# Activation-table warm-up on ScalarE and the point in the expert loop where the normalised token copies are made

A Trainium2 kernel in Tile, reviewed for correctness before it was run.

## The reference

~~~python
import jax, jax.numpy as jnp
from jax import lax
import numpy as np
D_MODEL = 1024
BATCH = 1
SEQ = 256
DEPTH = 2
GRID_W = 64
CTX_LEN = 256
HEAD_DIM = 64
N_HEADS_A = 8
N_KV_A = 2
N_HEADS_B = 8
N_KV_B = 2
BRANCH_WIDTH = 512
CONV_K = 3
WINDOW = 128
Q_BLOCK = 128
N_BRANCH = 3
N_EXPERTS = 16
EXPERT_HIDDEN = 1024
CAPACITY_FACTOR = 2
ROPE_BASE = 10000.0
EPS = 1e-6
NEG_INF = -1e30
KV_A = N_KV_A * HEAD_DIM
KV_B = N_KV_B * HEAD_DIM
KV_END = 2 * KV_A + 2 * KV_B
OFF_QA = KV_END
OFF_QB = OFF_QA + N_HEADS_A * HEAD_DIM
OFF_CONV = OFF_QB + N_HEADS_B * HEAD_DIM
OFF_GATE = OFF_CONV + 3 * BRANCH_WIDTH
PROJ_WIDTH = OFF_GATE + N_BRANCH * D_MODEL
kernel_name = "hybrid_parallel_gqa_window_shortconv_ecmoe_dit"
def rmsnorm(x, g):
    x32 = x.astype(jnp.float32)
    y = x32 * lax.rsqrt(jnp.mean(x32 * x32, axis=-1, keepdims=True) + EPS)
    return (y * g.astype(jnp.float32)).astype(x.dtype)
def modulate(h, shift, scale):
    return h * (1 + scale) + shift
def rope_tables(n):
    rows = n // GRID_W
    row = jnp.repeat(jnp.arange(rows, dtype=jnp.float32), GRID_W)
    col = jnp.tile(jnp.arange(GRID_W, dtype=jnp.float32), rows)
    n_freq = HEAD_DIM // 4
    inv = ROPE_BASE ** (-jnp.arange(n_freq, dtype=jnp.float32) / n_freq)
    ang = jnp.concatenate([row[:, None] * inv, col[:, None] * inv], axis=-1)
    return jnp.cos(ang), jnp.sin(ang)
def apply_rope(x, cos, sin):
    half = HEAD_DIM // 2
    c = cos[None, :, None, :].astype(x.dtype)
    s = sin[None, :, None, :].astype(x.dtype)
    x1, x2 = x[..., :half], x[..., half:]
    return jnp.concatenate([x1 * c - x2 * s, x2 * c + x1 * s], axis=-1)
def q_heads(p_q, qg, n_heads, n_kv, rope):
    B, n, _ = p_q.shape
    q = rmsnorm(p_q.reshape(B, n, n_heads, HEAD_DIM), qg)
    if rope is not None:
        q = apply_rope(q, *rope)
    return q.reshape(B, n, n_kv, n_heads // n_kv, HEAD_DIM)
def kv_heads(p_kv, kg_a, kg_b, rope):
    B, n, _ = p_kv.shape
    ka, va, kb, vb = jnp.split(p_kv, [KV_A, 2 * KV_A, 2 * KV_A + KV_B], axis=-1)
    ka = rmsnorm(ka.reshape(B, n, N_KV_A, HEAD_DIM), kg_a)
    kb = rmsnorm(kb.reshape(B, n, N_KV_B, HEAD_DIM), kg_b)
    va = va.reshape(B, n, N_KV_A, HEAD_DIM)
    vb = vb.reshape(B, n, N_KV_B, HEAD_DIM)
    if rope is not None:
        ka = apply_rope(ka, *rope)
        kb = apply_rope(kb, *rope)
    return ka, va, kb, vb
def attend(q, k, v, mask, sink):
    s = jnp.einsum('bqkgd,bskd->bkgqs', q, k, preferred_element_type=jnp.float32) * (HEAD_DIM ** -0.5)
    if mask is not None:
        s = jnp.where(mask, s, NEG_INF)
    if sink is not None:
        sk = jnp.broadcast_to(sink.astype(jnp.float32)[None, :, :, None, None], s.shape[:-1] + (1,))
        p = jax.nn.softmax(jnp.concatenate([s, sk], axis=-1), axis=-1)[..., :-1]
    else:
        p = jax.nn.softmax(s, axis=-1)
    return jnp.einsum('bkgqs,bskd->bqkgd', p.astype(v.dtype), v)
def to_blocks(q):
    B, n, KV, G, d = q.shape
    return q.reshape(B, n // Q_BLOCK, Q_BLOCK, KV, G, d).transpose(1, 0, 2, 3, 4, 5)
def from_blocks(o, n):
    nblk, B, qb, KV, G, d = o.shape
    return o.transpose(1, 0, 2, 3, 4, 5).reshape(B, n, KV * G * d)
def global_attention(q, k_lat, v_lat, k_ctx, v_ctx):
    k = jnp.concatenate([k_lat, k_ctx], axis=1)
    v = jnp.concatenate([v_lat, v_ctx], axis=1)
    o = lax.map(lambda qb: attend(qb, k, v, None, None), to_blocks(q))
    return from_blocks(o, q.shape[1])
def window_attention(q, k_lat, v_lat, k_ctx, v_ctx, sink):
    n = q.shape[1]
    nblk = n // Q_BLOCK
    pad = ((0, 0), (WINDOW, WINDOW), (0, 0), (0, 0))
    k_pad = jnp.pad(k_lat, pad)
    v_pad = jnp.pad(v_lat, pad)
    span = Q_BLOCK + 2 * WINDOW
    ctx_mask = jnp.ones((Q_BLOCK, k_ctx.shape[1]), dtype=bool)
    def block(args):
        i, qb = args
        start = i * Q_BLOCK
        kb = lax.dynamic_slice_in_dim(k_pad, start, span, axis=1)
        vb = lax.dynamic_slice_in_dim(v_pad, start, span, axis=1)
        qpos = start + jnp.arange(Q_BLOCK)
        kpos = start - WINDOW + jnp.arange(span)
        local = (jnp.abs(qpos[:, None] - kpos[None, :]) <= WINDOW) & (kpos >= 0)[None, :] & (kpos < n)[None, :]
        mask = jnp.concatenate([local, ctx_mask], axis=1)
        return attend(qb, jnp.concatenate([kb, k_ctx], axis=1), jnp.concatenate([vb, v_ctx], axis=1), mask, sink)
    o = lax.map(block, (jnp.arange(nblk), to_blocks(q)))
    return from_blocks(o, n)
def short_conv(p_conv, w):
    b_gate, c_gate, x_in = jnp.split(p_conv, 3, axis=-1)
    u = c_gate * x_in
    n = u.shape[1]
    up = jnp.pad(u, ((0, 0), (CONV_K // 2, CONV_K // 2), (0, 0)))
    conv = sum(w[j] * up[:, j:j + n] for j in range(CONV_K))
    return b_gate * conv
def merge_branches(o_a, o_b, o_c, gate_logits, w_branch, w_out):
    g_a, g_b, g_c = jnp.split(jax.nn.sigmoid(gate_logits), 3, axis=-1)
    merged = g_a * (o_a @ w_branch[0]) + g_b * (o_b @ w_branch[1]) + g_c * (o_c @ w_branch[2])
    return merged @ w_out
def latent_mixer(p, ctx_kv, rope, qg_a, kg_a, qg_b, kg_b, sink, conv_w, w_branch, w_out):
    ka, va, kb, vb = kv_heads(p[..., :KV_END], kg_a, kg_b, rope)
    ka_c, va_c, kb_c, vb_c = ctx_kv
    qa = q_heads(p[..., OFF_QA:OFF_QB], qg_a, N_HEADS_A, N_KV_A, rope)
    qb = q_heads(p[..., OFF_QB:OFF_CONV], qg_b, N_HEADS_B, N_KV_B, rope)
    o_a = global_attention(qa, ka, va, ka_c, va_c)
    o_b = window_attention(qb, kb, vb, kb_c, vb_c, sink.reshape(N_KV_B, N_HEADS_B // N_KV_B))
    o_c = short_conv(p[..., OFF_CONV:OFF_GATE], conv_w)
    return merge_branches(o_a, o_b, o_c, p[..., OFF_GATE:], w_branch, w_out)
def context_mixer(pc, ctx_kv, qg_a, qg_b, sink, conv_w, w_branch, w_out):
    B, L, _ = pc.shape
    ka_c, va_c, kb_c, vb_c = ctx_kv
    qa = q_heads(pc[..., OFF_QA:OFF_QB], qg_a, N_HEADS_A, N_KV_A, None)
    qb = q_heads(pc[..., OFF_QB:OFF_CONV], qg_b, N_HEADS_B, N_KV_B, None)
    o_a = attend(qa, ka_c, va_c, None, None).reshape(B, L, -1)
    o_b = attend(qb, kb_c, vb_c, None, sink.reshape(N_KV_B, N_HEADS_B // N_KV_B)).reshape(B, L, -1)
    o_c = short_conv(pc[..., OFF_CONV:OFF_GATE], conv_w)
    return merge_branches(o_a, o_b, o_c, pc[..., OFF_GATE:], w_branch, w_out)
def expert_choice_ffn(h, w_router, w_g, w_u, w_d):
    B, n, D = h.shape
    cap = CAPACITY_FACTOR * n // N_EXPERTS
    logits = jnp.einsum('bnd,de->ben', h, w_router, preferred_element_type=jnp.float32)
    aff = jax.nn.softmax(logits, axis=1)
    gate, idx = lax.top_k(aff, cap)
    bi = jnp.arange(B)[:, None, None]
    xs = h[bi, idx]
    a = jnp.einsum('becd,edf->becf', xs, w_g)
    u = jnp.einsum('becd,edf->becf', xs, w_u)
    y = jnp.einsum('becf,efd->becd', jax.nn.silu(a) * u, w_d)
    return jnp.zeros_like(h).at[bi, idx].add(y * gate[..., None].astype(y.dtype))
def setup_inputs(seed: int = 0) -> dict:
    key = jax.random.key(seed)
    ks = jax.random.split(key, 22)
    D = D_MODEL
    def nrm(k, shape, scale):
        return jax.random.normal(k, shape, jnp.float32) * scale
    return {
        "x": nrm(ks[0], (BATCH, SEQ, D), 1.0),
        "c": nrm(ks[1], (BATCH, D), 1.0),
        "ctx": nrm(ks[2], (BATCH, CTX_LEN, D), 1.0),
        "c_ctx": nrm(ks[3], (D,), 1.0),
        "w_ada": nrm(ks[4], (DEPTH, D, 6 * D), 0.5 * D ** -0.5),
        "b_ada": nrm(ks[5], (DEPTH, 6 * D), 0.02),
        "g_mix": 1.0 + nrm(ks[6], (DEPTH, D), 0.02),
        "g_ffn": 1.0 + nrm(ks[7], (DEPTH, D), 0.02),
        "w_in": nrm(ks[8], (DEPTH, D, PROJ_WIDTH), D ** -0.5),
        "qg_a": 1.0 + nrm(ks[9], (DEPTH, HEAD_DIM), 0.02),
        "kg_a": 1.0 + nrm(ks[10], (DEPTH, HEAD_DIM), 0.02),
        "qg_b": 1.0 + nrm(ks[11], (DEPTH, HEAD_DIM), 0.02),
        "kg_b": 1.0 + nrm(ks[12], (DEPTH, HEAD_DIM), 0.02),
        "sink_b": nrm(ks[13], (DEPTH, N_HEADS_B), 0.5),
        "conv_w": nrm(ks[14], (DEPTH, CONV_K, BRANCH_WIDTH), CONV_K ** -0.5),
        "w_branch": nrm(ks[15], (DEPTH, N_BRANCH, BRANCH_WIDTH, D), BRANCH_WIDTH ** -0.5),
        "w_out": nrm(ks[16], (DEPTH, D, D), D ** -0.5),
        "w_router": nrm(ks[17], (DEPTH, D, N_EXPERTS), D ** -0.5),
        "w_e_gate": nrm(ks[18], (DEPTH, N_EXPERTS, D, EXPERT_HIDDEN), D ** -0.5),
        "w_e_up": nrm(ks[19], (DEPTH, N_EXPERTS, D, EXPERT_HIDDEN), D ** -0.5),
        "w_e_down": nrm(ks[20], (DEPTH, N_EXPERTS, EXPERT_HIDDEN, D), EXPERT_HIDDEN ** -0.5),
    }
def reference(x, c, ctx, c_ctx, w_ada, b_ada, g_mix, g_ffn, w_in, qg_a, kg_a, qg_b, kg_b, sink_b,
              conv_w, w_branch, w_out, w_router, w_e_gate, w_e_up, w_e_down):
    n = x.shape[1]
    rope = rope_tables(n)
    silu_c = jax.nn.silu(c)
    silu_cc = jax.nn.silu(c_ctx)
    xc = ctx
    for l in range(DEPTH):
        last = l == DEPTH - 1
        mod = silu_c @ w_ada[l] + b_ada[l]
        sh1, sc1, gt1, sh2, sc2, gt2 = [m[:, None, :] for m in jnp.split(mod, 6, axis=-1)]
        modc = silu_cc @ w_ada[l] + b_ada[l]
        shc1, scc1, gtc1, shc2, scc2, gtc2 = jnp.split(modc, 6)
        hc = modulate(rmsnorm(xc, g_mix[l]), shc1, scc1)
        pc = hc @ (w_in[l][:, :KV_END] if last else w_in[l])
        ctx_kv = kv_heads(pc[..., :KV_END], kg_a[l], kg_b[l], None)
        h = modulate(rmsnorm(x, g_mix[l]), sh1, sc1)
        p = h @ w_in[l]
        x = x + gt1 * latent_mixer(p, ctx_kv, rope, qg_a[l], kg_a[l], qg_b[l], kg_b[l], sink_b[l],
                                   conv_w[l], w_branch[l], w_out[l])
        h2 = modulate(rmsnorm(x, g_ffn[l]), sh2, sc2)
        x = x + gt2 * expert_choice_ffn(h2, w_router[l], w_e_gate[l], w_e_up[l], w_e_down[l])
        if not last:
            xc = xc + gtc1 * context_mixer(pc, ctx_kv, qg_a[l], qg_b[l], sink_b[l], conv_w[l],
                                           w_branch[l], w_out[l])
            hc2 = modulate(rmsnorm(xc, g_ffn[l]), shc2, scc2)
            xc = xc + gtc2 * expert_choice_ffn(hc2, w_router[l], w_e_gate[l], w_e_up[l], w_e_down[l])
    return x
_drawn_inputs = setup_inputs
def setup_inputs(seed=0):
    import zlib
    import numpy as np
    out = dict(_drawn_inputs(seed))
    spreads = {}
    factors = {'ctx': 2.706,
     'g_mix': 4.532,
     'g_ffn': 6.314,
     'qg_a': 22.165,
     'kg_a': 23.655,
     'qg_b': 27.698,
     'kg_b': 31.77,
     'sink_b': 8.0}
    for name, (base, spread) in spreads.items():
        noise = np.random.default_rng([zlib.crc32(name.encode()), seed]).standard_normal(out[name].shape)
        drawn = base * np.exp(spread * noise) if base else spread * noise
        out[name] = __import__('jax').numpy.asarray(drawn.astype(out[name].dtype))
    for name, factor in factors.items():
        out[name] = (out[name] * factor).astype(out[name].dtype)
    return out
~~~

## The kernel before

This version passed the check below.

Parts that the change does not touch are left out, as marked.

~~~python
from collections import deque
from contextlib import ExitStack
import concourse.bass as bass
import concourse.tile as tile
from concourse import mybir
from concourse._compat import with_exitstack
F32 = mybir.dt.float32
F32R = mybir.dt.float32r
I32 = mybir.dt.int32
AF = mybir.ActivationFunctionType
OP = mybir.AluOpType
AX = mybir.AxisListType
PSUM = bass.MemoryType.PSUM
D = 1024
SEQ = 256
DEPTH = 2
HD = 64
NH = 8
BW = 512
WINDOW = 128
NE = 16
HID = 1024
CAP = 32
EPS = 1e-6
NEG = -1e30
SLOTS = 21
TMP = 4
FILL = [1.5, 0.7]
ADA_AT = {(0, 8 + i): [a] for i, a in enumerate([(0, 6), (0, 7), (0, 8), (0, 9), (0, 4), (0, 5)])}
# ... lines 30 to 32 left out
LIMIT = [(8, 2, 13, 14, 10), (8, 6, 16, 17, 17)]
class Arena:
# ... lines 35 to 41 left out
    def take(self, shape, dtype, name):
        i = self.free.popleft()
        return i, self.extra.get(i, self.pool).tile(shape, dtype, name=f"s{i}", tag=f"slot{i}")
# ... lines 45 to 71 left out
def hybrid_kernel(ctx, tc, x, c, cx, c_ctx, w_ada, b_ada, g_mix, g_ffn, w_in, qg_a, kg_a, qg_b, kg_b, sink_b,
                  conv_w, w_branch, w_out, w_router, w_e_gate, w_e_up, w_e_down, rope, out):
    nc = tc.nc
    PE, ACT, DVE, POOL = nc.tensor, nc.scalar, nc.vector, nc.gpsimd
    const = ctx.enter_context(tc.tile_pool(name="const", bufs=1))
    big = ctx.enter_context(tc.tile_pool(name="big", bufs=1))
    psum = ctx.enter_context(tc.tile_pool(name="psum", bufs=1, space=PSUM))
    ar = Arena(nc, big, SLOTS)
    def pmm(shape, name="mm"):
        return psum.tile(shape, F32, name=name, tag="mm", bufs=4)
    def ptp(shape, name="tp"):
        return psum.tile(shape, F32, name=name, tag="tp", bufs=1)
    def ppo(shape, name="po"):
        return psum.tile(shape, F32, name=name, tag="po", bufs=1)
    def pss(shape, name="ps"):
        return psum.tile(shape, F32, name=name, tag="ps", bufs=1)
# ... lines 88 to 94 left out
    epool = early.enter_context(tc.tile_pool(name="early", bufs=1))
    vst = epool.tile([128, 128], F32, name="vst")
    cst = epool.tile([40, 128], F32, name="cst")
# ... lines 98 to 103 left out
    wst = epool.tile([24, 256], F32, name="wst")
# ... lines 105 to 190 left out
    ip = epool.tile([128, 128], I32, name="ip")
    POOL.iota(ip, pattern=[[1, 128]], base=0, channel_multiplier=-1)
    ident = const.tile([128, 128], F32, name="ident")
    DVE.tensor_scalar(ident, ip, 0.0, None, op0=OP.is_equal)
    mask = const.tile([128, 2, 128], F32, name="mask")
    DVE.tensor_scalar(mask[:, 0], ip, 0.0, NEG, op0=OP.is_gt, op1=OP.mult)
    DVE.tensor_scalar(mask[:, 1], ip, 0.0, NEG, op0=OP.is_lt, op1=OP.mult)
    slots = const.tile([128, CAP], F32, name="slots")
    POOL.iota(slots, pattern=[[1, CAP]], base=1, channel_multiplier=0, allow_small_or_imprecise_dtypes=True)
    sel2 = const.tile([128, 32], F32, name="sel2")
    DVE.tensor_reduce(out=sel2, in_=ident.rearrange("p (j c) -> p c j", j=4), axis=AX.X, op=OP.add)
    sels = [sel2[:, s:s + 1].to_broadcast([128, 128]) for s in range(2)]
    magic = const.tile([128, 1], I32, name="magic")
    DVE.memset(magic, 0x5F3759E0)
    sact = const.tile([128, 8, 32], F32, name="sact")
    DVE.memset(sact, 0.0)
    wr = const.tile([128, 8, 32], F32, name="wr")
    DVE.memset(wr, 0.0)
    ropet = const.tile([128, 2, 2, HD], F32, name="ropet")
    gq = const.tile([128, 4, HD], F32, name="gq")
    nsink = const.tile([128, NH], F32, name="nsink")
    mod = const.tile([128, DEPTH, 4, 2, 8], F32, name="mod")
    stat = const.tile([128, 8, 32], F32, name="stat")
    nst = const.tile([128, 4, 4], F32, name="nst")
    junk = const.tile([128, 512], mybir.dt.bfloat16, name="junk")
    bw = const.tile([128, 2, NE], F32, name="bw")
    bwc = const.tile([32, 2], F32, name="bwc")
    vt = const.tile([128, 112], F32, name="vt")
    ct = const.tile([128, 40], F32, name="ct")
# ... lines 220 to 225 left out
    wt = const.tile([128, 24, 2], F32, name="wt")
# ... lines 227 to 230 left out
    th = epool.tile([128, 16], F32, name="th")
# ... lines 232 to 236 left out
    def rsqrt(o, v, n):
        t = stat[:, 7, 0:n]
        u = stat[:, 6, 0:n].bitcast(I32)
        y = stat[:, 5, 0:n]
        DVE.tensor_scalar(u, v.bitcast(I32), 1, -1, op0=OP.arith_shift_right, op1=OP.bitwise_xor)
        DVE.tensor_tensor(out=y.bitcast(I32), in0=u, in1=magic.to_broadcast([128, n]), op=OP.add)
# ... lines 243 to 248 left out
    def ada_a(l, cc, alloc=pmm, keep=None):
# ... lines 250 to 254 left out
        rows = keep or const.tile([128, 512], F32, name="rows", tag="rows", bufs=1)
        ACT.activation(rows, ps, AF.Copy)
        rows_of[l, cc] = rows
        for i in range(2):
            ar.done((("ada", l, cc), i))
    def gt_tile(l, kind):
        if (l, kind) not in gtt:
            n = 2 if l == 0 else 1
            if n == 2:
                gtt[l, kind] = ar.take([128, 2, D], F32, "gt")
            else:
                if "gtx" not in gtt:
                    i, t = ar.take([128, 2, D], F32, "gtx")
                    gtt["gtx"] = [i, t, 0]
                i, t, k = gtt["gtx"]
# ... lines 270 to 307 left out
    def ada_q(q, rows, ps):
# ... lines 309 to 316 left out
        for kind, o, r in parts:
            ACT.activation(r, o, AF.Copy)
            o = o[:, 0:4].rearrange("p (b s) -> p b s", b=2)
            for b in range(2):
# ... lines 321 to 327 left out
    def square(src, t, h):
        ACT.activation(junk, src(t)[:, 512 * h:512 * h + 512], AF.Square, scale=D ** -0.5,
                       accum_out=nst[:, h, t:t + 1])
    def inverse(a, b):
        DVE.scalar_tensor_tensor(nst[:, 2, a:b], nst[:, 0, a:b], EPS, nst[:, 1, a:b], op0=OP.add, op1=OP.add)
        rsqrt(nst[:, 3, a:b], nst[:, 2, a:b], b - a)
    def norm(src, dst, tiles):
        inverse(tiles[0], tiles[-1] + 1)
        for h in range(2):
            hs_ = slice(512 * h, 512 * h + 512)
            for t in tiles:
                if t % 2:
                    ACT.activation(dst(t)[:, hs_], src(t)[:, hs_], AF.Copy, scale=nst[:, 3, t:t + 1])
                else:
                    DVE.tensor_scalar(dst(t)[:, hs_], src(t)[:, hs_], nst[:, 3, t:t + 1], None, op0=OP.mult)
    def modulated(y, tiles, l, k, kd, o, alloc):
        ps = alloc([128, 512], "yT")
        for t in tiles:
            PE.transpose(ps[:, 128 * t:128 * t + 128], y(t)[:, 128 * k:128 * k + 128], ident)
        if 0 in tiles:
            ACT.activation(o[:, 0:256], ps[:, 0:256], AF.Identity, scale=mod[:, l, kd + 1, 0, k:k + 1],
                           bias=mod[:, l, kd, 0, k:k + 1])
        if 2 in tiles:
            DVE.tensor_scalar(o[:, 256:512], ps[:, 256:512], mod[:, l, kd + 1, 1, k:k + 1],
                              mod[:, l, kd, 1, k:k + 1], op0=OP.mult, op1=OP.add)
# ... lines 353 to 372 left out
    def mixer(l, last):
        cur[0] = l
        NTOK = 256 if last else 512
        tiles = [0, 1] if last else [0, 1, 2, 3]
        mix = ExitStack()
        pool = mix.enter_context(tc.tile_pool(name=f"mix{l}", bufs=1))
        def tmp(name="tmp"):
            return pool.tile([128, 512], F32, name=name, tag="tmp", bufs=TMP)
# ... lines 381 to 386 left out
        def split_one():
            if not pieces:
                return
            key, kk, over = pieces.popleft()
            w = ar.get(key)
            hi = pool.tile([128, 512], F32R, name="wh", tag="wh", bufs=4)
            lo = pool.tile([128, 512], F32R, name="wl", tag="wl", bufs=4)
            ACT.activation(hi, w[:, kk, :], AF.Copy)
            DVE.tensor_tensor(out=lo, in0=w[:, kk, :], in1=hi.bitcast(F32), op=OP.subtract)
            split_q.append((hi, lo))
            if over:
                ar.done(key)
        def piece():
            while len(split_q) < 4 and pieces:
                split_one()
            return split_q.popleft()
# ... lines 403 to 409 left out
        def take_pair(name, n):
            if n == 512:
                a, b = ar.take([128, 4, n], F32R, name + "h"), ar.take([128, 4, n], F32R, name + "l")
                return [a[0], b[0]], a[1], b[1]
            i, t = ar.take([128, 2, 4, n], F32R, name)
            return [i], t[:, 0], t[:, 1]
        def split_to(hi, lo, src):
            ACT.activation(hi, src, AF.Copy)
            DVE.tensor_tensor(out=lo, in0=src, in1=hi.bitcast(F32), op=OP.subtract)
        identr = pool.tile([128, 128], F32R, name="identr")
        DVE.tensor_copy(identr, ident)
        gcs = pool.tile([128, 2, 2, 4, HD], F32, name="gcs")
# ... lines 422 to 424 left out
        else:
            xt, cxt = xs["x"][1], xs["c"][1]
            iy, yt = ar.take([128, 2, D], F32, "yx")
        src = lambda t: (xt if t < 2 else cxt)[:, t % 2, :]
        dst = lambda t: (yt if t < 2 else cxt)[:, t % 2, :]
# ... lines 430 to 439 left out
        for part in range(4):
            hs.append(ar.take([128, 8, 256] if last else [128, 4, 512], F32R, f"h{part}"))
        def hpart(i, k, a, b):
            if last:
# ... lines 444 to 458 left out
        if l == 0:
            kv_ps.update({t: pmm([128, 512], "pt") for t in range(4)})
            for q in range(4):
# ... lines 462 to 464 left out
                for st in range(2):
                    if q == 0 and st == 1:
                        cxt = ar.get("c0")
                        first_norm([2, 3])
                    for k in range(2 * q, 2 * q + 2):
                        h_block(k, (ptp, ppo)[k % 2], [st])
                        if q < 2 and st == 0:
                            split_one()
            ar.done("x0")
            ar.done("c0")
        else:
# ... lines 476 to 479 left out
            for a in ada_at.get((0, "end"), ()):
                ada_a(*a, pss)
                ada_b(*a)
            ar.give(iy)
            ar.give(xs.pop("c")[0])
            kv_ps.update({t: pmm([128, 512], "pt") for t in range(4)})
# ... lines 486 to 516 left out
        for i in range(4):
            q.dma_start(out=wr[:, 2 * i:2 * i + 2, 0:NE],
                        in_=w_router[l, 256 * i:256 * i + 256].rearrange("(p k) e -> p k e", k=2))
        for t in range(2):
# ... lines 521 to 528 left out
        ar.limit(LIMIT[l][1])
        ikT = [ar.take([128, 4, 512], F32R, f"k{i}") for i in range(2)]
        iv = ar.take([128, 2048], F32, "v")
        kT, v = [a[1] for a in ikT], iv[1][:, 0:1024].rearrange("p (t f) -> p t f", t=4)
        P = iv[1][:, 1024:2048].rearrange("p (a k) -> p a k", a=2)
        iraw = [ar.take([128, 4, 512], F32, f"raw{b}") for b in range(2)]
        def evac_kv(t, ps):
            raw = iraw[0][1]
            ACT.activation(raw[:, t, :], ps, AF.Copy)
        def prep_kv():
            raw = iraw[0][1]
            ss = stat[:, 3, 0:16]
            rk = raw.rearrange("p t (b c) -> p t b c", b=2)
            for t in range(4):
# ... lines 543 to 549 left out
            DVE.tensor_scalar(ss, ss, 1.0 / HD, EPS, op0=OP.mult, op1=OP.add)
            r = stat[:, 4, 0:16]
            rsqrt(r, ss, 16)
            yield
            for t in range(4):
# ... lines 555 to 577 left out
                t3 = [pool.tile([128, 512], F32R, name="t3", tag="tmp", bufs=TMP) for _ in range(2)]
                t4 = [a.rearrange("p (g u d) -> p g u d", u=2, d=HD) for a in t3]
                ACT.activation(t4[0], twice, AF.Copy)
                DVE.tensor_tensor(out=t4[1], in0=twice, in1=t4[0].bitcast(F32), op=OP.subtract)
                yield
                for i in range(2):
                    pt = ptp([128, 4, 128], "kTp")
                    for g in range(4):
                        PE.transpose(pt[:, g, :].bitcast(F32R), t3[i][:, 128 * g:128 * g + 128], identr)
                    ACT.activation(kT[i][:, :, 128 * t:128 * t + 128], pt, AF.Copy)
                    yield
        def evac_q(b):
            def f(t, ps):
                ACT.activation(iraw[1 - b][1][:, t, :], ps, AF.Copy)
            return f
        def prep_q(b):
            qT[b] = [ar.take([128, 2048 // NTOK, NTOK], F32R, "qT") for _ in range(8 * NTOK // 2048)]
            raw = iraw[1 - b][1]
            n = 8 * len(tiles)
            ss = stat[:, 3, 0:n]
            for t in tiles:
                sq = tmp("sq")
                ACT.activation(sq, raw[:, t, :], AF.Square)
# ... lines 601 to 603 left out
            DVE.tensor_scalar(ss, ss, 1.0 / HD, EPS, op0=OP.mult, op1=OP.add)
            r = stat[:, 4, 0:n]
            rsqrt(r, ss, n)
            yield
            for t in tiles:
# ... lines 609 to 627 left out
                t3 = [pool.tile([128, 512], F32R, name="t3", tag="tmp", bufs=TMP) for _ in range(2)]
                for i in range(2):
                    t4 = t3[i].rearrange("p (g u d) -> p g u d", u=2, d=HD)
                    ACT.activation(t4[:, :, 0, :], o[:, 4 * i:4 * i + 4], AF.Copy)
                    DVE.tensor_tensor(out=t4[:, :, 1, :], in0=o[:, 4 * i:4 * i + 4], in1=t4[:, :, 0, :].bitcast(F32),
                                      op=OP.subtract)
                yield
                for i in range(2):
# ... lines 636 to 640 left out
                    else:
                        o4 = qT[b][0][1][:, 4 * i:4 * i + 4, 128 * t:128 * t + 128]
                    ACT.activation(o4, pt, AF.Copy)
                    yield
            if b == 0:
# ... lines 646 to 651 left out
        def attention(b):
            opair[b] = take_pair(f"o{b}", NTOK)
            _, oh, ol = opair[b]
            ipt = [ar.take([128, 4, 4, 128], F32, "PT") for _ in range(2)]
            for t in tiles:
                lat = t < 2
                nk = 4 if lat else 2
                k0 = 0 if lat else 2
                kw = 128 * nk
                mx, nb, sm, rc, es = [stat[:, 0, 8 * j:8 * j + 8] for j in range(4)] + [stat[:, 1, 0:8]]
                held = {}
                def scores(i):
                    S = held[0] = pss([128, 2, 512], "S")
                    for a in range(2):
                        for part in range(2):
                            PE.matmul(S[:, a, 0:kw], qhead(b, 2 * i + a)[:, 128 * t:128 * t + 128],
                                      kT[part][:, 2 * b + i // 2, 128 * k0:512], start=(part == 0), stop=(part == 1))
                    if lat and b == 1:
                        c0 = 128 if t == 0 else 0
                        DVE.tensor_tensor(out=S[:, :, c0:c0 + 128], in0=S[:, :, c0:c0 + 128],
# ... lines 672 to 678 left out
                def weights(i):
                    S = held.pop(0)
                    h = slice(2 * i, 2 * i + 2)
                    for a in range(2):
                        j = 2 * i + a
                        ACT.activation(P[:, a, 0:kw], S[:, a, 0:kw], AF.Exp, scale=0.125,
                                       bias=nb[:, j:j + 1], accum_out=sm[:, j:j + 1])
                    if b == 1:
                        DVE.tensor_tensor(out=es[:, h], in0=nb[:, h], in1=nsink[:, h], op=OP.subtract)
                        ACT.activation(es[:, h], es[:, h], AF.Exp)
                def scale(i):
                    h = slice(2 * i, 2 * i + 2)
                    if b == 1:
# ... lines 692 to 696 left out
                def transp(i, a):
# ... lines 698 to 703 left out
                    else:
                        ACT.activation(dstp, pt[:, 0:nk], AF.Copy)
                for i in range(5):
                    if i < 4:
# ... lines 708 to 714 left out
                    if i < 4:
                        weights(i)
                        yield
                        scale(i)
                        yield
                yield
                O = ppo([128, 512], "O")
# ... lines 722 to 729 left out
                O4 = O.rearrange("p (g q) -> p g q", g=4)
                ACT.activation(oh[:, :, s], O4, AF.Copy)
                DVE.tensor_tensor(out=ol[:, :, s], in0=O4, in1=oh[:, :, s].bitcast(F32), op=OP.subtract)
                yield
# ... lines 734 to 751 left out
        ada_step()
        tok_chunk(tiles, evac_q(0))
        filler.append(prep_q(0))
        ada_step()
        while len(filler) > 1:
            fill(1)
        tok_chunk(tiles, evac_q(1))
        filler.append(prep_q(1))
        filler.append(attention(0))
        filler.append(attention(1))
        filler.append(free_kv())
        ada_step()
        ns = 1 if last else 2
        opair[2] = take_pair("o2", NTOK)
        iu, u = ar.take([128, 4, NTOK], F32, "u")
        iw, cv = ar.take([128, 4, NTOK], F32, "cv")
        def st(ap):
            return ap.rearrange("p (s n) -> p s n", s=ns)
        def evac_c(b, ps):
            ACT.activation(u[:, b, :], ps, AF.Copy)
        def evac_x(b, ps):
            DVE.tensor_tensor(out=u[:, b, :], in0=u[:, b, :], in1=ps, op=OP.mult)
# ... lines 774 to 801 left out
        for bi, b in enumerate((2, 0, 1)):
            for h in range(2):
                it, T = ar.take([128, 4, NTOK], F32, "T")
                if len(im) < nm and bi == 0:
                    im.append(ar.take([128, 8 // nm, NTOK], F32, "m"))
                def evac_g(j, ps):
                    ACT.activation(T[:, j, :], ps, AF.Tanh, scale=0.5)
                def evac_p(j, ps):
                    d = 4 * h + j
# ... lines 811 to 817 left out
                feat_chunk(8, hrhs, evac_g)
                if bi == 2 and h == 1:
                    for a in hs[:2 if last else 4]:
                        ar.give(a[0])
                ada_step()
                if bi and h == 0:
                    drain()
                if bi == 2 and h == 0:
                    mg = [take_pair(f"mg{i}", NTOK) for i in range(2)]
                feat_chunk(4, lambda k: (opair[b][1][:, k, :], opair[b][2][:, k, :]), evac_p)
# ... lines 828 to 844 left out
        pb = ptp([128, 2, 32], "bwb")
        for s in range(ns):
            PE.matmul(pb[:, s, :], bwc[:, s:s + 1].to_broadcast([32, 128]), ident[0:32, 0:32], start=True, stop=True)
        DVE.tensor_copy(bw[:, 0:ns], pb[:, 0:ns, 0:NE])
        lg = ppo([64, 256], "lg")
        for h in range(2):
            ps = {t: pmm([128, 512], "po") for t in tiles}
            for k4 in range(2):
                ws = [piece() for _ in range(4)]
                for t, k in [(t, k) for k in range(4) for t in tiles] if k4 == 0 else \
                        [(t, k) for t in tiles for k in range(4)]:
                    s = slice(128 * t, 128 * t + 128)
                    mm3(ps[t], (mg[k4][1][:, k, s], mg[k4][2][:, k, s]), ws[k], k4 + k == 0, k4 + k == 4)
                if h == 1:
                    for i in mg[k4][0]:
                        ar.give(i)
            for t in tiles:
                tt = tmp("res")
                DVE.tensor_tensor(out=tt, in0=ps[t], in1=g1[:, t // 2, 512 * h:512 * h + 512], op=OP.mult)
# ... lines 864 to 866 left out
            if h == 1:
                inverse(0, len(tiles))
            for k in range(4 * h, 4 * h + 4):
                ps = pmm([128, 512], "xT")
                for t in tiles:
                    PE.transpose(ps[:, 128 * t:128 * t + 128], xt(t)[:, feats(k)], ident)
                hT = tmp("hT")
                ACT.activation(hT[:, 0:256], ps[:, 0:256], AF.Copy, scale=mod[:, l, 3, 0, k:k + 1])
                if not last:
                    DVE.tensor_scalar(hT[:, 256:512], ps[:, 256:512], mod[:, l, 3, 1, k:k + 1], None, op0=OP.mult)
                for s in range(ns):
                    PE.matmul(lg[32 * s:32 * s + 32], wr[:, k, :], hT[:, 256 * s:256 * s + 256], start=(k == 0),
                              stop=(k == 7))
# ... lines 880 to 884 left out
    def experts(l, last, lg):
        tiles = [0, 1] if last else [0, 1, 2, 3]
        ns = 1 if last else 2
        NR = 32 * ns
        NC = 32 * ns
        ex = ExitStack()
        pool = ex.enter_context(tc.tile_pool(name=f"ex{l}", bufs=1))
        if last:
            ar.extra[SLOTS] = ex.enter_context(tc.tile_pool(name="extra", bufs=1))
            ar.give(SLOTS)
        X = lambda t: xs["x" if t < 2 else "c"][1][:, t % 2, :]
        iy = []
        Y = lambda t: iy[t // 2][1][:, t % 2, :]
        rt = pool.tile([64, 4, 256], F32, name="rt", tag="ys0", bufs=1)
        L, Lr, sel, cs = [rt[:, i] for i in range(4)]
        PA = pool.tile([64, 2, 256], F32, name="PA", tag="PA" if last else "SP", bufs=1)
        tk = pool.tile([128, 160], F32, name="tk", tag="XS" if last else "tk", bufs=1)
        m8 = tk[0:64, 128:160]
        DVE.tensor_copy(L[0:NR], lg[0:NR])
        gt_tile(l, 5)
        def gap(first):
            for a in ada_at.get((l, "gap"), ()):
                if a[1] < 10:
                    if not first:
                        ada_a(*a)
                        ada_b(*a)
                elif (a[1] == 10) == first:
                    ada_a(*a, pmm if first else pss, pool.tile([128, 512], F32, name="rows", tag="gu", bufs=2))
        pt = pss([128, 2, 64], "lgT")
        for t in range(2):
            PE.transpose(pt[:, t, 0:NR], L[0:NR, 128 * t:128 * t + 128], ident[0:NR, 0:NR])
        af = tk[:, 0:128].rearrange("p (t r) -> p t r", t=2)
        DVE.memset(af, 0.0)
        av = af[:, :, 0:NR].rearrange("p t (s e) -> p t s e", e=32)[:, :, :, 0:NE]
        lv = pt[:, :, 0:NR].rearrange("p t (s e) -> p t s e", e=32)[:, :, :, 0:NE]
        mx = stat[:, 0, 0:2 * ns].rearrange("p (t s) -> p t s", t=2)
        sm = stat[:, 1, 0:2 * ns].rearrange("p (t s) -> p t s", t=2)
        full = [128, 2, ns, NE]
        rstd = nst[:, 3, 0:2 * ns].rearrange("p (s t) -> p t s", t=2)
        DVE.tensor_tensor(out=av, in0=lv, in1=rstd.unsqueeze(3).to_broadcast(full), op=OP.mult)
        DVE.tensor_tensor(out=av, in0=av, in1=bw[:, 0:ns].unsqueeze(1).to_broadcast(full), op=OP.add)
        DVE.tensor_reduce(out=mx, in_=av, axis=AX.X, op=OP.max)
        DVE.tensor_tensor(out=av, in0=av, in1=mx.unsqueeze(3).to_broadcast(full), op=OP.subtract)
        ACT.activation(av, av, AF.Exp)
        DVE.tensor_reduce(out=sm, in_=av, axis=AX.X, op=OP.add)
        DVE.reciprocal(sm, sm)
        DVE.tensor_tensor(out=av, in0=av, in1=sm.unsqueeze(3).to_broadcast(full), op=OP.mult)
        aff = pool.tile([128, 2 * ns, NE], F32, name="aff")
        DVE.tensor_copy(aff.rearrange("p (s t) e -> p t s e", t=2), av)
        gap(True)
        pt = pss([64, 256], "affT")
        for t in range(2):
            PE.transpose(pt[0:NR, 128 * t:128 * t + 128], af[:, t, 0:NR], ident)
        DVE.tensor_copy(PA[0:NR, 1], pt[0:NR])
        gap(False)
        cur = PA[:, 1]
        for r in range(4):
            DVE.max(out=m8[0:NR, 8 * r:8 * r + 8], in_=cur[0:NR])
            DVE.match_replace(out=Lr[0:NR], in_to_replace=m8[0:NR, 8 * r:8 * r + 8], in_values=cur[0:NR],
                              imm_value=-1.0)
            cur = Lr
        DVE.tensor_tensor(out=sel[0:NR], in0=PA[0:NR, 1], in1=Lr[0:NR], op=OP.not_equal)
        DVE.tensor_tensor_scan(out=cs[0:NR], data0=sel[0:NR], data1=sel[0:NR], initial=0.0, op0=OP.add, op1=OP.max)
        DVE.tensor_tensor(out=PA[0:NR, 0], in0=cs[0:NR], in1=sel[0:NR], op=OP.mult)
        pos = pool.tile([128, 4, NE], F32, name="pos")
        pt = ptp([128, 2, 64], "posT")
        for t in range(2):
            PE.transpose(pt[:, t, 0:NR], PA[0:NR, 0, 128 * t:128 * t + 128], ident[0:NR, 0:NR])
        for s in range(ns):
            DVE.tensor_copy(pos[:, 2 * s:2 * s + 2, :], pt[:, :, 32 * s:32 * s + NE])
        XG, hot = {}, {}
        def one_hot(g):
            if last:
                i, XS = None, gtt[l, 2][1][:, 0].rearrange("p (d e c) -> p d e c", d=8, e=4) if g % 2 else \
                    pool.tile([128, 8, 4, NC], F32, name="XS", tag="XS", bufs=1)
            else:
                i, XS = ar.take([128, 8, 4, NC], F32, "XS")
            XG[g] = (i, XS)
            OH = pool.tile([128, 2 * ns, 4, CAP], F32, name="OH", tag="OH", bufs=1)
            OG = None if last else pool.tile([128, 4, 7, CAP], F32, name="OG", tag="OG", bufs=1)
            hot[g] = (OH, OG)
            for t in tiles:
                DVE.tensor_tensor(out=OH[:, t], in0=pos[:, t, 4 * g:4 * g + 4].unsqueeze(2).to_broadcast([128, 4, CAP]),
                                  in1=slots.unsqueeze(1).to_broadcast([128, 4, CAP]), op=OP.is_equal)
            for b0, n in () if last else ((0, 4), (4, 3)):
                DVE.tensor_tensor(out=OG[:, :, b0:b0 + n], in0=OH[:, :, 0:n],
                                  in1=aff[:, :, 4 * g:4 * g + n].unsqueeze(3).to_broadcast([128, 2 * ns, n, CAP]),
                                  op=OP.mult)
            if g == 0:
                for t in tiles:
                    ACT.activation(OH[:, t], OH[:, t], AF.Copy, scale=nst[:, 3, t:t + 1])
        def gather(g, h):
            OH, XS = hot[g][0], XG[g][1]
            for s in range(ns):
                pt = (ptp, ppo)[(h + s) % 2]([128, 4, 128], "xg")
                for j in range(4):
# ... lines 981 to 983 left out
                for j in range(4):
# ... lines 985 to 989 left out
                    else:
                        ACT.activation(o, i_, AF.Identity, scale=a, bias=b)
        back = {}
        def block(e, s, h):
            return (e + s + 2 * h) % 4
        def way_back(e):
            if last:
                pt = ptp([128, 2, 128], "OGT")
                four = pool.tile([128, 2, 4, CAP], F32, name="four", tag="four", bufs=1)
# ... lines 999 to 1004 left out
                back[e] = pool.tile([128, 2, 128], F32, name="SP", tag="SP", bufs=2)
                ACT.activation(back[e], pt, AF.Copy)
                return
            OG = hot[e // 4][1]
            back[e // 4] = pool.tile([128, 2, 4, 128], F32, name="SP", tag="SP", bufs=1)
            for h in range(2):
                pt = (ptp, ppo)[h]([128, 4, 128], "OGT")
                for t in tiles:
                    o = block(0, 4 - t // 2, -h) % 4
                    PE.transpose(pt[:, t, :], OG[:, t, o:o + 4].rearrange("p e c -> p (e c)"), ident)
                ACT.activation(back[e // 4][:, h], pt, AF.Copy)
        nf = 1 if last else 2
        gps = {}
        def gate_up(e, q, ks=(0, 1)):
            if q == 0 and 0 in ks:
                for f0 in range(nf):
                    gps[f0] = pmm([128, 512], "gu")
# ... lines 1022 to 1037 left out
        for a in ada_at.get((l, "gap"), ()):
            if a[1] >= 10:
                ada_b(*a, pss)
        g2 = [gtt[l, 5][1][:, s, :] for s in range(ns)]
        ar.limit(LIMIT[l][3])
        ys, halves = None, False
        def evac(e, py, h):
            hs_ = slice(512 * h, 512 * h + 512)
            if last:
                DVE.tensor_tensor(out=ys[0][:, hs_], in0=py[:, h, :], in1=g2[0][:, hs_], op=OP.mult)
                return
            for s in range(ns):
                r = slice(32 * block(e, s, h), 32 * block(e, s, h) + 32)
                DVE.tensor_tensor(out=ys[s][r, hs_], in0=py[r, e % 2, :], in1=g2[s][r, hs_], op=OP.mult)
        def scatter(e, h):
            hs_ = slice(512 * h, 512 * h + 512)
            for t in range(2):
                for s in range(ns):
                    po = (ptp, ppo)[(s if ns == 2 else t)]([128, 512], "sc")
                    w = back[e][:, t] if last else back[e // 4][:, h, 2 * s + t]
                    PE.matmul(po, w, ys[s][:, hs_], start=True, stop=True)
                    o = X(2 * s + t)[:, hs_]
                    DVE.tensor_tensor(out=o, in0=o, in1=po, op=OP.add)
                    if e == NE - 1:
                        if last:
                            nc.sync.dma_start(out=out[0, 128 * t:128 * t + 128, hs_], in_=o)
                        else:
                            square(X, 2 * s + t, h)
        def down(e, py, h, qs):
            for q in qs:
                w = ar.get(("d", l, e, h, q // 2) if halves else ("d", l, e, q))
                for ff in range(2 * q, 2 * q + 2):
                    rhs = w[:, ff % 4, :] if halves else w[:, ff % 2, 512 * h:512 * h + 512]
                    r0 = 32 * (ff % 4)
                    PE.matmul(py[r0:r0 + 32, h, :], aT[:, ff, :], rhs, start=(ff < 4), stop=(ff >= 4))
        order = tc.manual_schedule(engines={mybir.EngineType.PE})
        order.__enter__()
        for e in range(NE):
            if e == NE - 2:
                ar.limit(LIMIT[l][4])
            aT = pool.tile([128, 8, NC], F32, name="aT", tag="aT", bufs=2)
            gus = []
            for q in range(2 if e == 0 else 1, 4):
                gate_up(e, q)
                if last and e and q == (1 if e == NE - 1 else 2):
                    way_back(e - 1)
                    scatter(e - 1, 0)
                    scatter(e - 1, 1)
            for f0 in range(nf):
                gu = pool.tile([128, 512], F32, name="gu", tag="gu", bufs=2)
                ACT.activation(gu, gps[f0], AF.Copy)
                gus.append(gu)
            if e == 0:
                iy += [ar.take([128, 2, D], F32, f"y{i}") for i in range(ns)]
                for h in range(2):
                    for t in tiles:
                        ACT.activation(Y(t)[:, 512 * h:512 * h + 512], X(t)[:, 512 * h:512 * h + 512], AF.Copy,
                                       scale=nst[:, 3, t:t + 1])
            if e and not last and e % 4 == 0:
                scatter(e - 1, 0)
                scatter(e - 1, 1)
            if e == NE - 1 if last else e % 4 == 1:
                way_back(e)
            if last or e % 4 == 0:
                ys = [pool.tile([128, D], F32, name="ys", tag=f"ys{s}", bufs=1) for s in range(ns)]
            ahead = e % 4 == 2 and e + 2 < NE
            if ahead:
                one_hot(e // 4 + 1)
                gather(e // 4 + 1, 0)
            if e % 4 == 3:
                i = XG.pop(e // 4)[0]
                if i is not None:
                    ar.give(i)
            if e + 1 < NE:
                gate_up(e + 1, 0, (0,))
            for f0, gu in enumerate(gus):
                pt = pmm([128, 4, 128], "guT")
                for j in range(4):
                    PE.transpose(pt[:, j, :], gu[:, feats(j)], ident)
                pt = pt.rearrange("p j (f a c) -> p f j a c", a=2, c=NC)
                o = aT.rearrange("p (f j) c -> p f j c", j=4)[:, f0:2:nf]
                ACT.activation(o, pt[:, :, :, 0, :], AF.Silu)
                DVE.tensor_tensor(out=o, in0=o, in1=pt[:, :, :, 1, :], op=OP.mult)
            if ahead:
                gather(e // 4 + 1, 1)
            if e + 1 < NE:
                gate_up(e + 1, 0, (1,))
            if last or e % 2 == 0:
                py = pss([128, 2, 512], "py")
            halves = (l, e) == (DEPTH - 1, NE - 1)
            if halves:
                for h in range(2):
                    for i in range(2):
                        down(e, py, h, (2 * i, 2 * i + 1))
                        ar.done(("d", l, e, h, i))
                    evac(e, py, h)
                    scatter(e, h)
                continue
            if last:
                for q in (0, 2):
                    for h in range(2):
                        down(e, py, h, (q, q + 1))
                    for i in (q, q + 1):
                        ar.done(("d", l, e, i))
            else:
                for q in range(4):
                    w = ar.get(("d", l, e, q))
                    for ff in range(2 * q, 2 * q + 2):
                        for h in range(2):
                            for s in range(ns):
                                r0 = 32 * block(e, s, h)
                                PE.matmul(py[r0:r0 + 32, e % 2, :], aT[:, ff, 32 * s:32 * s + 32],
                                          w[:, ff % 2, 512 * h:512 * h + 512], start=(ff == 0), stop=(ff == 7))
                    ar.done(("d", l, e, q))
            for h in range(2):
                evac(e, py, h)
                if e == NE - 1:
                    scatter(e, h)
        order.__exit__(None, None, None)
        for a in iy:
            ar.give(a[0])
        if l == 0:
            ar.give(gtt.pop((0, 5))[0])
        ex.close()
    for l in range(DEPTH):
        last = l == DEPTH - 1
        ar.limit(LIMIT[l][0])
        lg = mixer(l, last)
        experts(l, last, lg)
_INS = ['x', 'c', 'ctx', 'c_ctx', 'w_ada', 'b_ada', 'g_mix', 'g_ffn', 'w_in', 'qg_a', 'kg_a', 'qg_b', 'kg_b',
        'sink_b', 'conv_w', 'w_branch', 'w_out', 'w_router', 'w_e_gate', 'w_e_up', 'w_e_down']
def _rope():
    import numpy as np
    row = np.repeat(np.arange(SEQ // 64, dtype=np.float32), 64)
    col = np.tile(np.arange(64, dtype=np.float32), SEQ // 64)
# ... lines 1173 to 1176 left out
def kernel(**inputs):
# ... lines 1178 to 1188 left out
    for name, a in arrays.items():
        args.append(nc.dram_tensor(name, a.shape, _mybir.dt.from_np(a.dtype), kind="ExternalInput").ap())
    args.append(nc.dram_tensor("out_0_dram", (1, SEQ, D), _mybir.dt.float32, kind="ExternalOutput").ap())
# ... lines 1192 to 1196 left out
~~~

## The change

The change aims to move ScalarE table switches off the critical path of the expert phase. A one-element Silu is issued right after the router softmax's Exp, and a one-element Exp after the last Silu of layer 0, so that each table set is already loaded when real work needs it. The normalised token copies `Y`, which are first needed by the second expert group, are made after the first expert's Silu, so they no longer delay it. Results should stay the same.

~~~diff
--- before.py
+++ after.py
@@ -927,8 +927,9 @@
         DVE.tensor_tensor(out=av, in0=av, in1=mx.unsqueeze(3).to_broadcast(full), op=OP.subtract)
         ACT.activation(av, av, AF.Exp)
         DVE.tensor_reduce(out=sm, in_=av, axis=AX.X, op=OP.add)
         DVE.reciprocal(sm, sm)
+        ACT.activation(junk[:, 0:1], stat[:, 1, 0:1], AF.Silu)
         DVE.tensor_tensor(out=av, in0=av, in1=sm.unsqueeze(3).to_broadcast(full), op=OP.mult)
         aff = pool.tile([128, 2 * ns, NE], F32, name="aff")
         DVE.tensor_copy(aff.rearrange("p (s t) e -> p t s e", t=2), av)
         gap(True)
@@ -1086,14 +1087,8 @@
             for f0 in range(nf):
                 gu = pool.tile([128, 512], F32, name="gu", tag="gu", bufs=2)
                 ACT.activation(gu, gps[f0], AF.Copy)
                 gus.append(gu)
-            if e == 0:
-                iy += [ar.take([128, 2, D], F32, f"y{i}") for i in range(ns)]
-                for h in range(2):
-                    for t in tiles:
-                        ACT.activation(Y(t)[:, 512 * h:512 * h + 512], X(t)[:, 512 * h:512 * h + 512], AF.Copy,
-                                       scale=nst[:, 3, t:t + 1])
             if e and not last and e % 4 == 0:
                 scatter(e - 1, 0)
                 scatter(e - 1, 1)
             if e == NE - 1 if last else e % 4 == 1:
@@ -1117,8 +1112,16 @@
                 pt = pt.rearrange("p j (f a c) -> p f j a c", a=2, c=NC)
                 o = aT.rearrange("p (f j) c -> p f j c", j=4)[:, f0:2:nf]
                 ACT.activation(o, pt[:, :, :, 0, :], AF.Silu)
                 DVE.tensor_tensor(out=o, in0=o, in1=pt[:, :, :, 1, :], op=OP.mult)
+            if e == NE - 1 and not last:
+                ACT.activation(junk[:, 0:1], aT[:, 7, 0:1], AF.Exp, scale=0.0)
+            if e == 0:
+                iy += [ar.take([128, 2, D], F32, f"y{i}") for i in range(ns)]
+                for h in range(2):
+                    for t in tiles:
+                        ACT.activation(Y(t)[:, 512 * h:512 * h + 512], X(t)[:, 512 * h:512 * h + 512], AF.Copy,
+                                       scale=nst[:, 3, t:t + 1])
             if ahead:
                 gather(e // 4 + 1, 1)
             if e + 1 < NE:
                 gate_up(e + 1, 0, (1,))
~~~

## The check

The check is the build for the chip, then a run in the instruction-level simulator with its race detector on. The run must end, and the outputs must be finite and agree with the reference within bounds. The ways it can end:

A. it passes
B. a data race: two accesses to the same memory (SBUF, PSUM or DRAM) that nothing orders, a PSUM bank conflict among them
C. a semaphore race: a wait that different increments can meet, or an increment or clear that is not ordered with a wait and can change what the wait sees
D. deadlock or hang: instructions wait on each other for ever, whether the build finds the cycle, the simulator stops, or the run times out
E. NaN or inf turns up in an output or on the way
F. wrong values: finite, but they differ from the reference by more than the check allows
G. a read of memory that was never written or still holds another tile's data, or an access out of bounds
H. the build refuses the kernel: no space, an operand or instruction that the hardware rules do not allow, or a check of the builder such as low-precision accumulation
I. the chip stops the program with an error

## The review, before the run

**Moved `Y` copies: values.** They read `X(t)` and `nst[:, 3, t:t + 1]`, so neither may change between the old place and the new one.
- Only `scatter` writes `X` here. With `last` it first runs at e = 1 (`if last and e and q == ...`). In layer 0 it first runs at e = 4 (`if e and not last and e % 4 == 0`).
- The copies are still traced inside the e = 0 trip, so they precede both, and Tile orders the later write after the read.
- `nst[:, 3]` is written by `inverse`, which the visible expert code never calls. `square` writes only rows 0 and 1, at e = 15.

**Moved `Y` copies: readers.** Group 0 is gathered before the loop while `iy` is still empty. `one_hot` folds the scale into `OH` for `g == 0`, so that gather cannot use `Y`. The first gather that can is `gather(1, 0)` at e = 2, because `ahead` needs `e % 4 == 2`. `gate_up(1, 0, (0,))`, now traced before the take, belongs to group 0.

**Arena slots.** This is the place of least trust, because `take` is `self.free.popleft()` and part of `Arena` is not shown. Between the two positions only `gate_up(1, 0, (0,))` can touch the arena, and it might free a slot and start another weight load.
- `LIMIT` reads as a cap on weight slots: it drops to 2 in layer 0's mixer while many activation slots are held.
- Layer 0: the cap is 14 of 21 slots. The others are x, c, gt, XS0, two `iy` and XS1, which makes 7, so 14 + 7 = 21. At the new take four of those are held, leaving at least 3 free for a need of 2.
- Layer 1: 22 slots with the extra one and a cap of 17. x and gtx are held, leaving about 3 free for a need of 1.
- The cap is set before the loop by `ar.limit(LIMIT[l][3])`, so it covers both positions.

**Deadlock.** A freed slot's earlier readers all come before the new take in code order, and PE is held to code order by `manual_schedule`. Serial execution in code order remains feasible. No PE instruction in e = 0 waits for `Y`, and no PSUM tile is added.

**Dummy Silu.** It reads `stat[:, 1, 0:1]`, the first element of `sm`. `tensor_reduce` and `reciprocal` have just written it on all 128 partitions, for ns = 1 and ns = 2 alike. The sum lies between 1 and 16, so the input is finite. DVE to ACT is a tracked read after write. The following multiply only reads `sm`, and later writes of `stat` are tracked.

**Dummy Exp.** It runs only in layer 0, at e = 15.
- `aT[:, 7, 0:1]` is f = 1, j = 3, c = 0. With nf = 2, the f0 = 1 trip writes it by Silu and then by the DVE multiply, so it is initialised and ordered.
- `scale=0.0` gives exp(0) = 1 for finite input. Without it, large `aT` values could overflow.
- `aT`'s `pool` stays open until `ex.close()`, and the extra reader can at most delay the tile's release.

**`junk`.** It is a constant bf16 SBUF tile, visibly written only by ACT in `square` and by these dummies, and nothing shown reads it. There is no `accum_out`, so no low-precision accumulation is added. A one-element bf16 SBUF write is aligned, and the PSUM narrow-write rule does not apply.

**Tables.** The Trainium skill's page "ScalarE: Activation LUTs" says the back end places a load before every activation that needs one, and that copy is in every set. A dummy therefore changes when a load happens, not what later functions compute. Silu and Exp without an explicit bias are already used in the kernel.

**Python scope.** `iy +=` stays in `experts`, `aT` is bound earlier in the trip, and the new lines precede the `halves` branch and its `continue`.

Chances: A 94%, B 1%, C 0.5%, D 1.5%, E 0.5%, F 0.5%, G 0.5%, H 1%, I 0.5%.

Forecast: A

## The result

The version passed the check. It also gave the right result on a Trainium2 chip.

## An earlier try

An earlier version of this change produced NaN or inf:

~~~text
NonfiniteError: dt.float32@aT_6765_set+448:[[512, 128], [1, 1]]_acted has 6 nonfinite elements, 4.6875%
~~~

From that version to this one:

~~~diff
--- before.py
+++ after.py
@@ -1108,19 +1108,19 @@
             for f0, gu in enumerate(gus):
                 pt = pmm([128, 4, 128], "guT")
                 for j in range(4):
                     PE.transpose(pt[:, j, :], gu[:, feats(j)], ident)
                 pt = pt.rearrange("p j (f a c) -> p f j a c", a=2, c=NC)
                 o = aT.rearrange("p (f j) c -> p f j c", j=4)[:, f0:2:nf]
                 ACT.activation(o, pt[:, :, :, 0, :], AF.Silu)
                 DVE.tensor_tensor(out=o, in0=o, in1=pt[:, :, :, 1, :], op=OP.mult)
             if e == NE - 1 and not last:
-                ACT.activation(junk[:, 0:1], aT[:, 7, 0:1], AF.Exp)
+                ACT.activation(junk[:, 0:1], aT[:, 7, 0:1], AF.Exp, scale=0.0)
             if e == 0:
                 iy += [ar.take([128, 2, D], F32, f"y{i}") for i in range(ns)]
                 for h in range(2):
                     for t in tiles:
                         ACT.activation(Y(t)[:, 512 * h:512 * h + 512], X(t)[:, 512 * h:512 * h + 512], AF.Copy,
                                        scale=nst[:, 3, t:t + 1])
             if ahead:
                 gather(e // 4 + 1, 1)
             if e + 1 < NE:
~~~

## Which parts matter

Each of these was run through the same check:

- the change without its part at lines 931 to 931 (from `DVE.tensor_tensor(out=av, in0=av, in1=sm.unsqueeze(3).to_broadcast(ful`) of the kernel before: passed the check
- the change without its part at lines 1090 to 1095 (from `if e == 0:`) of the kernel before: was refused by the build ("IndexError: pop from an empty deque /   line 1202, in kernel: hybrid_kernel(tc, *args) /   line 1175, in hybrid_kernel: experts(l, last, lg)")
- the change without its part at lines 1121 to 1121 (from `if ahead:`) of the kernel before: was refused by the build ("IndexError: list index out of range /   line 1161, in hybrid_kernel: experts(l, last, lg) /   line 1101, in experts: gather(e // 4 + 1, 0)")

## Why

**Dummy Exp.** The line is `ACT.activation(junk[:, 0:1], aT[:, 7, 0:1], AF.Exp, scale=0.0)`. An earlier try had the same line without `scale=0.0` and failed: "dt.float32@aT_6765_set+448:[[512, 128], [1, 1]]_acted has 6 nonfinite elements, 4.6875%".

- In layer 0, `NC` is 64, so a row of `aT` holds 8 × 64 = 512 elements, and `aT[:, 7, 0:1]` starts at 7 × 64 = 448. The message fits that operand, and 6 of 128 partitions is 4.6875%.
- `aT` holds silu(gate) × up, which has no upper bound. In fp32, exp passes the largest finite value at an input of about 88.7.
- The result goes to `junk`, which nothing shown reads, but the check looks for NaN or inf on the way as well as in the output.
- With `scale=0.0`, finite input gives exp(0) = 1. Infinite input would give 0 × inf = NaN, so this form still needs `aT` to be finite. The pass agrees with that.

**Order of that read.** With `nf = 2`, index 7 is f = 1, j = 3, written in the `f0` = 1 trip by `ACT.activation(o, ..., AF.Silu)` and then by the `DVE.tensor_tensor` multiply. The dummy comes after both in code order, and Tile orders it after the multiply. Placed before the `f0` loop, it would read an `aT` not yet written for that expert (not run).

**Dummy Silu.** It reads `stat[:, 1, 0:1]`, the first element of `sm`, after `tensor_reduce` and `DVE.reciprocal(sm, sm)`. The maximum was subtracted before Exp, so each sum of 16 terms is between 1 and 16 and the reciprocal is between 1/16 and 1. Silu of that is finite. The version without this line passed too, so the check does not depend on it.

**Moved `Y` copies: latest place.** The block must precede the first reader of `Y`. The version without the added hunk was refused with "list index out of range", raised under `gather(e // 4 + 1, 0)`. `ahead` needs `e % 4 == 2`, so the first such call is at e = 2 for group 1. The gather of group 0 had run with `iy` empty, as the fold of `nst[:, 3]` into `OH` for `g == 0` suggests. The new place, at e = 0, is early enough.

**Moved `Y` copies: same values.** The copies must read `X` before the experts add to it. Scatter first runs at e = 4 in layer 0 and e = 1 in layer 1. Both are later in code order, and Tile makes the later write of `X` wait for the earlier read. Moving the block into the e = 4 trip after `scatter` would normalise updated tokens in layer 0 (not run; the build would fail at e = 2 first).

**Arena slots.** `take` is `self.free.popleft()`, with no fallback. The version that kept the old block as well took the `iy` slots twice and was refused: "pop from an empty deque". The budget cannot absorb the duplicate set, so the deletion is part of the move. The full change builds, so slots remain for the `iy` tiles at the new place.

**What is not settled.** The traceback for the empty deque stops at `experts(l, last, lg)`, so neither the layer nor the failing call is named. By the review's count, layer 0 is the tight one: 14 weight slots plus 7 others fill all 21. No run dropped the dummy Exp alone; it went only with the whole hunk. No timing is shown, so whether the warm-ups shorten the kernel is unknown.

## On a chip

The chip run also gave the right result, so little is left open for correctness on the inputs it used. By the Trainium skill's page "ScalarE: Activation LUTs", an activation whose function is missing from the loaded table set writes wrong values without a fault, and the back end normally prevents this with a load before each activation that needs one. That the warm-ups save any time rests on nothing shown.

## The review in hindsight

The forecast was right. The step that carried most weight is "Without it, large `aT` values could overflow": it names the failure of the earlier try and explains why `scale=0.0` is there.

The claim that `gather(1, 0)` at e = 2 is the first reader of `Y` is confirmed by the run without the added hunk, which failed under that call.

The slot count rested on reading `LIMIT` as a cap on weight slots. It fits the refusal of the doubled `take`, though that traceback does not confirm the numbers. One detail left unstated: the dummy Silu reads the reciprocal of the sum, between 1/16 and 1, where the review gives only the range of the sum. The conclusion that it is finite stands.

## What to carry to other kernels

A dummy instruction issued only for a side effect such as a table load still computes on its operand, and a result nobody uses can fail a check for inf on the way. Bound its input, or, where the function is finite at 0 as Exp is, cancel it with `scale=0.0` and check that the operand itself is written, ordered before the read, and finite. When an allocation and its copies are moved, find the first reader, the first later writer of the source, and the free slots at the new place; the build refused both the version with the block gone and the version with it doubled.
